# A change to a kernel

A Trainium2 kernel in Tile for eight cores. Each change is traced through the code before it is run; then its result is given, and at the end why.

## The inputs

From the reference program:

~~~python
D_MODEL = 1024
BATCH = 1
SEQ = 512
DEPTH = 2
HEAD_DIM = 64
SSD_WIDTH = D_MODEL // 2
SSD_HEADS = SSD_WIDTH // HEAD_DIM
SSD_GROUPS = 2
SSD_STATE = 128
SSD_CONV = 4
SSD_CHUNK = 128
SSD_CONV_DIM = SSD_WIDTH + 2 * SSD_GROUPS * SSD_STATE
SB_WIDTH = D_MODEL // 4
SB_HEADS = SB_WIDTH // HEAD_DIM
SB_BLOCK = 128
NSA_WIDTH = D_MODEL // 4
NSA_HEADS = NSA_WIDTH // HEAD_DIM
CMP_LEN = 32
CMP_STRIDE = 16
SEL_BLOCK = 64
SEL_TOPK = 16
WINDOW = 512
NSA_QBLOCK = 128
FORCE_SCORE = 1e9
MIX_WIDTH = SSD_WIDTH + SB_WIDTH + NSA_WIDTH
ROT_DIM = HEAD_DIM // 4
ROPE_THETA = 500000.0
PEER_HEADS = 8
N_KEYS = 128
N_EXPERTS = N_KEYS * N_KEYS
PEER_TOPK = 16
PEER_QDIM = 256
PEER_TOKEN_BLOCK = 128
NORM_EPS = 1e-6
IN_SIZES = (SSD_WIDTH, SSD_CONV_DIM, SSD_HEADS, 3 * SB_WIDTH, NSA_WIDTH, 6 * HEAD_DIM, 3 * NSA_HEADS)
IN_DIM = sum(IN_SIZES)
IN_SPLITS = tuple(sum(IN_SIZES[:i + 1]) for i in range(len(IN_SIZES) - 1))
kernel_name = "hybrid_ssd_stickbreak_nsa_peer"
def setup_float32(seed: int = 0) -> dict:
    key = jax.random.key(0)
    ks = jax.random.split(key, 24)
    L, D = DEPTH, D_MODEL
    nrm = lambda k, shape, scale: jax.random.normal(k, shape, jnp.float32) * scale
    dt0 = jnp.exp(jax.random.uniform(ks[5], (L, SSD_HEADS), jnp.float32, math.log(1e-3), math.log(1e-1)))
    return {
        "x": nrm(ks[0], (BATCH, SEQ, D), 1.0),
        "norm1_w": 1.0 + nrm(ks[1], (L, D), 0.02),
        "w_in": nrm(ks[2], (L, D, IN_DIM), D ** -0.5),
        "conv_w": nrm(ks[3], (L, SSD_CONV, SSD_CONV_DIM), SSD_CONV ** -0.5),
        "conv_b": nrm(ks[4], (L, SSD_CONV_DIM), 0.02),
        "dt_bias": dt0 + jnp.log(-jnp.expm1(-dt0)),
        "a_log": jnp.log(jax.random.uniform(ks[6], (L, SSD_HEADS), jnp.float32, 1.0, 16.0)),
        "d_skip": 1.0 + nrm(ks[7], (L, SSD_HEADS), 0.02),
        "ssd_norm_w": 1.0 + nrm(ks[8], (L, SSD_WIDTH), 0.02),
        "sb_out_w": 1.0 + nrm(ks[9], (L, SB_WIDTH), 0.02),
        "nsa_q_norm_w": 1.0 + nrm(ks[10], (L, HEAD_DIM), 0.02),
        "nsa_k_norm_w": 1.0 + nrm(ks[11], (L, 3, HEAD_DIM), 0.02),
        "nsa_cmp_pos": nrm(ks[12], (L, 2, CMP_LEN, HEAD_DIM), 0.1),
        "nsa_cmp_w": nrm(ks[13], (L, 2, CMP_LEN * HEAD_DIM, HEAD_DIM), (CMP_LEN * HEAD_DIM) ** -0.5),
        "nsa_out_w": 1.0 + nrm(ks[14], (L, NSA_WIDTH), 0.02),
        "w_out": nrm(ks[15], (L, MIX_WIDTH, D), MIX_WIDTH ** -0.5),
        "norm2_w": 1.0 + nrm(ks[16], (L, D), 0.02),
        "peer_w_q": nrm(ks[17], (L, D, PEER_HEADS * PEER_QDIM), D ** -0.5),
        "peer_sub_keys": nrm(ks[18], (L, 2, N_KEYS, PEER_QDIM // 2), (PEER_QDIM // 2) ** -0.5),
        "peer_u": nrm(ks[19], (L, N_EXPERTS, D), D ** -0.5),
        "peer_v": nrm(ks[20], (L, N_EXPERTS, D), (PEER_HEADS * PEER_TOPK) ** -0.5),
    }
def setup_float32(seed=0):
    import zlib
    import numpy as np
    out = dict(_drawn_inputs(seed))
    spreads = {}
    factors = {'conv_b': 2.833,
     'd_skip': 6.479,
     'ssd_norm_w': 3.981,
     'sb_out_w': 5.266,
     'nsa_q_norm_w': 5.759,
     'nsa_k_norm_w': 6.968,
     'nsa_out_w': 5.031,
     'norm2_w': 8.0}
    for name, (base, spread) in spreads.items():
        noise = np.random.default_rng([zlib.crc32(name.encode()), seed]).standard_normal(out[name].shape)
        drawn = base * np.exp(spread * noise) if base else spread * noise
        out[name] = __import__('jax').numpy.asarray(drawn.astype(out[name].dtype))
    for name, factor in factors.items():
        out[name] = (out[name] * factor).astype(out[name].dtype)
    return out
def setup_inputs():
    return {k: jnp.asarray(v).astype(jnp.bfloat16) for k, v in setup_float32(0).items()}
~~~

## The kernel

This version passes the check below. Parts that the changes do not touch are left out, as marked.

~~~python
from contextlib import ExitStack
import ml_dtypes
import numpy as np
import concourse.bass as bass
from concourse import mybir
F32 = mybir.dt.float32
F16 = mybir.dt.float16
BF16 = mybir.dt.bfloat16
U32 = mybir.dt.uint32
ACT = mybir.ActivationFunctionType
ALU = mybir.AluOpType
AX = mybir.AxisListType.X
GROUPS = [list(range(8))]
DEPTH = 2
NEG = -1.0e30
EIGHT = ("core_a", "core_b", "hbm")
def input_shard_spec():
    return {
        "x": (None, EIGHT, None),
        "dt_bias": (None, EIGHT),
        "a_log": (None, EIGHT),
        "d_skip": (None, EIGHT),
        "peer_u": (None, EIGHT, None),
        "peer_v": (None, EIGHT, None),
    }
def _tables():
# ... lines 27 to 42 left out
    i16 = np.broadcast_to(np.tile(np.arange(16), 16)[None, :], (128, 256))
    half = np.concatenate([iota, negtri, sel.reshape(128, 256), i16], 1)
    full = np.concatenate([tri, dmask, kcs], 1)
    pm, pq = [], []
    for p in range(2):
        ta = 64 * (i // 32) + 32 * p + i % 32
        tb = ta + 256
        k = np.arange(512)
        na = np.where(k[None, :256] <= ta[:, None], 0.0, NEG)
        nb = np.where(k[None, :] <= tb[:, None], 0.0, NEG)
        cend = np.arange(32) * 16 + 31
        cend[31] = 1 << 20
# ... lines 55 to 58 left out
        for kb in range(4):
            kk = kb * 128 + i
            if kb < 2:
                cols.append(kk[:, None] < ta[None, :])
            cols.append(kk[:, None] < tb[None, :])
        sm = np.concatenate(cols, 1).astype(np.float64)
        pm.append(np.concatenate([na, nb, ca, cb, np.where(sm > 0, 0.0, NEG), sm], 1))
        pq.append(np.concatenate([cs[ta], cs[tb], av], 1))
    return (ident.astype(np.float16), half.astype(np.float16), full.astype(np.float32),
            np.stack(pm).astype(ml_dtypes.bfloat16), np.stack(pq).astype(np.float32))
def kernel(tc, ins, outs):
# ... lines 70 to 80 left out
    V, S, G, T = nc.vector, nc.scalar, nc.gpsimd, nc.tensor
    dma = nc.sync.dma_start
    with tc.sbuf_pool(name="const", bufs=1) as cp, tc.sbuf_pool(name="w", bufs=1) as wp, \
            tc.psum_pool(name="ps", bufs=8) as pp, ExitStack() as es:
        def after(inst, on, sync=True):
            cls = mybir.DependencyClass.Sync if sync else mybir.DependencyClass.NoSync
            tc.add_manual_dep(inst.ins, on.ins.name, mybir.DependencyInfo(cls, mybir.DependencyReason.DATA), reason="issue order")
            return inst
        def psf(name="ps"):
            return pp.tile([128, 512], F32, name=name, tag="ps")
        def psh(dt=F16, name="ps"):
            return pp.tile([128, 1024], dt, name=name, tag="ps")
        tp_cm = tc.sbuf_pool(name="mix0", bufs=1)
        tp = tp_cm.__enter__()
        x = cp.tile([64, 1024], F32, name="x")
        xb = tp.tile([64, 1024], BF16, name="xb")
        dma(out=xb[:], in_=ins["x"][0, :, :])
        identh = cp.tile([128, 128], F16, name="identh")
        dma(out=identh[:], in_=id_d[:, :])
        nwl = tp.tile([32, 128], BF16, name="nwl")
        dma(out=nwl[0:16, :], in_=ins["norm1_w"][:, :].rearrange("l (k p) -> (l k) p", p=128))
        dma(out=nwl[16:32, :], in_=ins["norm2_w"][:, :].rearrange("l (k p) -> (l k) p", p=128))
        eps = cp.tile([128, 1], F32, name="eps")
        identb = cp.tile([128, 128], BF16, name="identb")
        NLE = "natural_log_exp_and_others"
        first_tab = S.preload_act_table_set(NLE)
        G.memset(eps[:], 1e-6)
        V.tensor_copy(identb[:], identh[:])
        V.tensor_copy(x[:], xb[:])
        def transposed(src, rows, cols, name, dt=F32):
            pt = psh(BF16)
            T.transpose(pt[0:cols, 0:rows], src, identb[0:rows, 0:rows])
            o = cp.tile([cols, rows], dt, name=name)
            S.copy(o[:], pt[0:cols, 0:rows])
            return o
        nwT = transposed(nwl[:], 32, 128, "nwT")
        def rstd(out, ssq, n, bias=None):
            S.activation(out, ssq, ACT.Ln, bias=eps[0:out.shape[0], :], scale=1.0 / n)
            S.activation(out, out, ACT.Exp, scale=-0.5)
        def w8(name, tag, bufs=1):
            return wp.tile([128, 4096], BF16, name=name, tag=tag, bufs=bufs)
        gather = {}
        def norm_gather(pool, wcol, name, xin):
            sq = pool.tile([64, 1024], BF16, name=name + "sq", tag="k2", bufs=2)
            ssq = pool.tile([64, 1], F32, name=name + "ss")
            S.activation(sq[:], xin[:], ACT.Square, accum_out=ssq[:])
            rs = pool.tile([64, 1], F32, name=name + "rs")
            rstd(rs[:], ssq[:], 1024)
            hh = pool.tile([64, 1024], F16, name=name + "h", tag="k2", bufs=2)
            V.tensor_scalar(hh[:], xin[:], rs[:], None, ALU.mult)
            pt = psh()
            for k in range(8):
                T.transpose(pt[:, 64 * k:64 * k + 64], hh[:, 128 * k:128 * k + 128], identh[0:64, 0:64])
            mine = pool.tile([128, 8, 64], F16, name=name + "m")
            gather[name] = V.tensor_tensor(mine[:], pt[:, 0:512].rearrange("p (k t) -> p k t", k=8),
                            nwT[:, wcol:wcol + 8].unsqueeze(2).to_broadcast([128, 8, 64]), ALU.mult)
            ha = wp.tile([128, 8, 8, 64], F16, name=name + "a", tag="ha", bufs=1)
            with tc.collective(replica_groups=GROUPS, shared_outs=[ha[:]], sems=1) as cc:
                (recv,) = cc.sems
                n = cc.remote_dma_broadcast_einops(ha[:], mine[:], remote_sem=recv, repeat="R p k t -> S p k R t")
                cc.wait_inc(recv, n, acquire=[ha[:]])
            return mine, ha
        wset = {}
        def load_in(l):
            win = ins["w_in"][l, :, :].rearrange("(k p) n -> p k n", p=128)
            wN = wp.tile([128, 8, 516], BF16, name=f"wN{l}", tag="wN", bufs=1)
            for (o, n, src) in [(0, 384, 2568), (384, 64, hd * 64 + 2056), (448, 1, pid + 1536), (449, 64, hd * 64 + 2312),
                                (513, 3, hd * 3 + 2952)]:
                dma(out=wN[:, :, o:o + n], in_=win[:, :, bass.ds(src, n)])
            wset[l] = [None, wN, None]
        def load_in2(l, on=None):
            win = ins["w_in"][l, :, :].rearrange("(k p) n -> p k n", p=128)
            wTv = w8(f"wT{l}", "wT")[:].rearrange("p (k n) -> p k n", k=8)
            for (o, n, src) in [(128, 128, grp * 128 + 1024), (256, 128, grp * 128 + 1280), (0, 64, pid * 64 + 512),
                                (64, 64, pid * 64), (384, 64, hd * 64 + 1800), (448, 64, hd * 64 + 1544)]:
                d = dma(out=wTv[:, :, o:o + n], in_=win[:, :, bass.ds(src, n)])
                if on is not None:
                    after(d, on)
            wset[l][0] = wTv
        def load_cmp(l):
            cw = wp.tile([128, 32, 64], BF16, name=f"cw{l}", tag="cw", bufs=1)
            for kv in range(2):
                dma(out=cw[64 * kv:64 * kv + 64, :, :], in_=ins["nsa_cmp_w"][l, kv, :, :].rearrange("(i d) e -> d i e", d=64))
            wset[l][2] = cw
        def load_out(l, on):
            wo = [w8(f"wo{l}{q}", f"wo{q}") for q in range(2)]
            wod = ins["w_out"][l, :, :].rearrange("(b d) n -> d b n", d=64)
            for q in range(2):
                for hf in range(2):
                    after(dma(out=wo[q][64 * hf:64 * hf + 64, :].rearrange("p (b n) -> p b n", b=4),
                        in_=wod[:, 8 * hf + 4 * q:8 * hf + 4 * q + 4, :]), on)
            def wov(half, b, n0):
                return wo[b // 4][64 * half:64 * half + 64, (b % 4) * 1024 + n0:(b % 4) * 1024 + n0 + 512]
            return wov
        def load_u(l):
            UT = [w8(f"UT{l}{q}", f"U{q}") for q in range(4)]
            for q in range(4):
                dma(out=UT[q][:].rearrange("p (a d) -> p a d", a=4),
                    in_=ins["peer_u"][l, 512 * q:512 * q + 512, :].rearrange("(a p) d -> p a d", p=128))
            return UT
        def transpose_u(UT, i0, i1):
            for i in range(i0, i1):
                u = UT[i // 4][:, 1024 * (i % 4):1024 * (i % 4) + 1024]
                pt = psh(BF16)
                for k in range(8):
                    T.transpose(pt[:, 128 * k:128 * k + 128], u[:, 128 * k:128 * k + 128], identb[:])
                (V.tensor_copy if i % 2 == 0 else S.copy)(u, pt[:])
        load_in(0)
        _, ha = norm_gather(tp, 0, "n10", xb)
        load_in2(0, gather["n10"])
        tf = cp.tile([128, tf_np.shape[1]], F32, name="tf")
        dma(out=tf[:], in_=tf_d[:, :])
        th = cp.tile([128, th_np.shape[1]], F16, name="th")
        pmb = cp.tile([128, pm_np.shape[2]], BF16, name="pmb")
        pq = cp.tile([128, pq_np.shape[2]], F32, name="pq")
        cvl = tp.tile([10, 320], BF16, name="cvl")
# ... lines 197 to 202 left out
        scl = tp.tile([128, 3, DEPTH], BF16, name="scl")
# ... lines 204 to 208 left out
        qkwb = tp.tile([128, DEPTH, 4, 64], BF16, name="qkwb")
        dma(out=qkwb[:, :, 0, :], in_=ins["nsa_q_norm_w"][:, :].partition_broadcast(128))
        dma(out=qkwb[:, :, 1:4, :], in_=ins["nsa_k_norm_w"][:, :, :].partition_broadcast(128))
        posl = tp.tile([32, DEPTH, 128], BF16, name="posl")
        dma(out=posl[:].rearrange("i l (v d) -> i (l v) d", v=2), in_=ins["nsa_cmp_pos"][:, :, :, :].rearrange("l v i d -> i (l v) d"))
        ynl = tp.tile([16, 128], BF16, name="ynl")
# ... lines 215 to 217 left out
        skl = tp.tile([128, DEPTH * 2, 128], BF16, name="skl")
# ... lines 219 to 225 left out
        i16 = th[:, 512:768].rearrange("p (k a) -> p k a", k=16)
# ... lines 227 to 232 left out
        negones = cp.tile([128, 128], F16, name="negones")
        ones32 = cp.tile([128, 128], F32, name="ones32")
        onesb = cp.tile([128, 128], BF16, name="onesb")
# ... lines 236 to 239 left out
        UT = load_u(0)
        for l in range(DEPTH):
# ... lines 242 to 246 left out
            with ExitStack() as ms:
# ... lines 248 to 254 left out
                hq = mp.tile([128, 8, 8, 32], F16, name="hq")
                ihq = V.tensor_copy(hq[:], ha[:, :, :, bass.ds(par * 32, 32)])
                wov = load_out(l, ihq)
                def projT(o, n, rhs, ncol):
                    ps = psf("prT")
                    for k in range(8):
                        T.matmul(ps[0:n, 0:ncol].rearrange("p (r t) -> p r t", r=8), wTv[:, k, o:o + n],
                                 rhs(k), start=(k == 0), stop=(k == 7))
                    return ps
                full = lambda k: ha[:, k, :, :]
                half = lambda k: hq[:, k, :, :]
                nat = mp.tile([128, 4, 452], F16, name="nat")
# ... lines 267 to 271 left out
                qn = mp.tile([128, 2, 67], F32, name="qn")
# ... lines 273 to 279 left out
                sz = mp.tile([64, 512], F16, name="sz")
                for q, (o, n) in enumerate([(0, 128), (128, 128), (256, 128)]):
                    ps = projT(o, n, full, 512)
                    nch = 64 if q == 0 else 128
                    pad = mp.tile([nch, 516], F16, name=f"pad{q}")
# ... lines 285 to 290 left out
                sbk = mp.tile([64, 512], F16, name="sbk")
                V.tensor_copy(sbk[:], psk[0:64, :])
                psqq = projT(448, 64, half, 256)
                sbq = mp.tile([64, 256], F16, name="sbq")
                V.tensor_scalar(sbq[:], psqq[0:64, 0:256], 0.125, None, ALU.mult)
                if l == 0:
# ... lines 297 to 300 left out
                            diag = cp.tile([128, DEPTH * 3 * 4, 128], BF16, name="diag")
# ... lines 302 to 310 left out
                            scf = cp.tile([128, 3, DEPTH], F32, name="scf")
                            G.tensor_copy(scf[:], scl[:])
                            aneg = cp.tile([128, DEPTH], F32, name="aneg")
                            S.activation(aneg[:], scf[:, 1, :], ACT.Exp)
                            G.tensor_scalar(aneg[:], aneg[:], -1.0, None, ALU.mult)
                            iotax = cp.tile([128, 128, 8], F16, name="iotax")
                            G.tensor_copy(iotax[:], iotah.unsqueeze(2).to_broadcast([128, 128, 8]))
                            posT = [transposed(posl[:, m, :], 32, 128, f"posT{m}") for m in range(DEPTH)]
                            qkw = cp.tile([128, DEPTH, 4, 64], F32, name="qkw")
                            G.tensor_copy(qkw[:], qkwb[:])
                            ynT = transposed(ynl[:], 16, 128, "ynT")
                            skT = cp.tile([128, DEPTH * 2, 128], BF16, name="skT")
# ... lines 323 to 326 left out
                dt = mp.tile([128, 4], F32, name="dt")
                dtm = mp.tile([128, 4], F32, name="dtm")
# ... lines 329 to 333 left out
                Ad = mp.tile([128, 8], F32, name="Ad")
# ... lines 335 to 338 left out
                kall = mp.tile([128, 4, 3, 64], F16, name="kall")
                kin = nat[:, :, 128:384].rearrange("p i (b c d) -> p i b c d", b=2, c=2)[:, :, :, 0, :]
                sqk = mp.tile([128, 4, 2, 64], F32, name="sqk")
                V.tensor_tensor(sqk[:], kin, kin, ALU.mult)
                ssk = mp.tile([128, 10], F32, name="ssk")
                V.reduce_sum(ssk[:, 0:8], sqk[:].rearrange("p i b d -> p (i b) d"), axis=AX)
                sqq = mp.tile([128, 2, 64], F32, name="sqq")
                V.tensor_tensor(sqq[:], qn[:, :, 0:64], qn[:, :, 0:64], ALU.mult)
                V.reduce_sum(ssk[:, 8:10], sqq[:], axis=AX)
                rk = mp.tile([128, 10], F32, name="rk")
# ... lines 349 to 354 left out
                qf = mp.tile([128, 2, 64], F32, name="qf")
                for a in range(2):
                    V.scalar_tensor_tensor(qf[:, a, :], qn[:, a, 0:64], rk[:, 8 + a:9 + a], qkw[:, l, 0, :], ALU.mult, ALU.mult)
                sg = mp.tile([128, 2, 3], F32, name="sg")
                S.activation(sg[:], qn[:, :, 64:67], ACT.Exp, scale=-1.0)
                conv, silus = [], []
                for q in range(3):
# ... lines 362 to 366 left out
                    cvo = mp.tile([nch, 512], F16, name=f"cvo{q}")
# ... lines 368 to 382 left out
                ncs = mp.tile([128, 4], F32, name="ncs")
                V.tensor_scalar(ncs[:], csc[:, 0:4], -1.0, None, ALU.mult)
                csd = mp.tile([128, 4, 128], F32, name="csd", tag="f2")
# ... lines 386 to 390 left out
                X = mp.tile([128, 4, 64], F16, name="X")
# ... lines 392 to 394 left out
                for i in range(4):
                    n = 512 - 128 * i
                    L = mp.tile([128, 512], F32, name="L", tag="k2", bufs=2)
# ... lines 398 to 402 left out
                    M = mp.tile([128, 512], F16, name="M", bufs=2)
                    V.tensor_tensor(M[:, 0:n], cb[:, 0:n], L[:, 0:n], ALU.mult)
                    T.matmul(yps[0:64, 128 * i:512], X[:, i, :], M[:, 0:n], start=(i == 0), stop=(i == 3))
                send = mp.tile([128, 8, 64], F16, name="send")
                yv = mp.tile([64, 512], F32, name="yv", tag="f2")
                V.scalar_tensor_tensor(yv[:], xs[:], scf[0:64, 2, l:l + 1], yps[0:64, :], ALU.mult, ALU.add)
                V.tensor_tensor(send[0:64].rearrange("p s t -> p (s t)"), yv[:], sz[:], ALU.mult)
                cols = [(0, 0, 256), (256, 0, 256), (512, 128, 256), (640, 128, 256)]
                def zmm(b0, b1, close):
                    for kb in range(4):
                        o, q0, q1 = cols[kb]
                        t = b0 if kb < 2 else b1
                        oo = o % 512
                        T.matmul(t[:, oo:oo + q1 - q0], sbk[:, 128 * kb:128 * kb + 128], sbq[:, q0:q1],
                                 start=True, stop=close)
                z0, z1 = psf("z0"), psf("z1")
                zmm(z0, z1, True)
                za = mp.tile([128, 768], F32, name="za")
                sp = mp.tile([128, 768], F16, name="sp")
# ... lines 422 to 441 left out
                wv = mp.tile([128, 768], F16, name="wv")
# ... lines 443 to 450 left out
                def rope(dst, src, cs, n, m):
# ... lines 452 to 455 left out
                    t1 = mp.tile(shp, F32, name=f"rt1{n}")
                    t2 = mp.tile(shp, F32, name=f"rt2{n}")
                    t3 = mp.tile(shp, F32, name=f"rt3{n}")
                    t4 = mp.tile(shp, F32, name=f"rt4{n}")
# ... lines 460 to 466 left out
                kh = mp.tile([128, 4, 4, 64], F16, name="kh", tag="h2")
                kr = mp.tile([128, 4, 3, 64], F16, name="kr")
# ... lines 469 to 472 left out
                qh = mp.tile([128, 2, 2, 64], F16, name="qh")
# ... lines 474 to 483 left out
                kswT = mp.tile([128, 512], F16, name="kswT")
                kcvT = mp.tile([128, 528], F16, name="kcvT")
                qT = mp.tile([128, 256], F16, name="qT")
# ... lines 487 to 490 left out
                kcp = mp.tile([128, 32, 32], F16, name="kcp", tag="h2")
# ... lines 492 to 500 left out
                vcm = mp.tile([128, 64], F16, name="vcm")
                G.memset(vcm[:], 0.0)
                V.tensor_copy(vcm[0:32, :], vcps[0:32, 0:64])
                kcs_sq = mp.tile([32, 64], F32, name="kcs_sq")
                ssc = mp.tile([32, 1], F32, name="ssc")
                S.activation(kcs_sq[:], kcps[0:32, 0:64], ACT.Square, accum_out=ssc[:])
                rsc = mp.tile([32, 1], F32, name="rsc")
                rstd(rsc[:], ssc[:], 64)
                kcm = mp.tile([32, 64], F16, name="kcm")
                V.scalar_tensor_tensor(kcm[:], kcps[0:32, 0:64], rsc[:], qkw[0:32, l, 1, :], ALU.mult, ALU.mult)
                ptc = psh()
                T.transpose(ptc[0:64, 0:32], kcm[:], identh[0:32, 0:32])
                kcT = mp.tile([64, 32], F16, name="kcT")
                V.tensor_copy(kcT[:], ptc[0:64, 0:32])
                mx = mp.tile([128, 6], F32, name="mx")
                ll = mp.tile([128, 6], F32, name="ll")
                sA0, sA1, sB0, sB1 = psf("sA0"), psf("sA1"), psf("sB0"), psf("sB1")
                for b, (sA, sB) in enumerate([(sA0, sB0), (sA1, sB1)]):
                    r = slice(64 * b, 64 * b + 64)
                    T.matmul(sA[:, 0:256], qT[r, 0:128], kswT[r, 0:256], start=True, stop=True)
                    T.matmul(sB[:], qT[r, 128:256], kswT[r, :], start=True, stop=True)
                for a in range(2):
                    T.matmul(sA0[:, 256 + 32 * a:288 + 32 * a], qT[0:64, 128 * a:128 * a + 128], kcT[:], start=True, stop=True)
                sm = mp.tile([128, 1600], F32, name="sm")
                ph = mp.tile([128, 1600], F16, name="ph")
# ... lines 526 to 528 left out
                for q, (src, msk, o, n) in enumerate(lay):
                    V.tensor_tensor(sm[:, o:o + n], src, msk, ALU.add)
                    V.reduce_max(mx[:, q:q + 1], sm[:, o:o + n], axis=AX, negate=True)
                for q, (src, msk, o, n) in enumerate(lay):
                    S.activation(ph[:, o:o + n], sm[:, o:o + n], ACT.Exp, bias=mx[:, q:q + 1], accum_out=ll[:, q:q + 1])
                V.tensor_scalar(sg[:], sg[:], 1.0, None, ALU.add)
                V.reciprocal(sg[:], sg[:])
                rl = mp.tile([128, 6], F32, name="rl")
# ... lines 537 to 544 left out
                for q in range(8):
                    T.transpose(pt0[:, 128 * q:128 * q + 128], ph[:, 512 + 128 * q:640 + 128 * q], identh[:])
                for q in range(4):
                    T.transpose(pt1[:, 128 * q:128 * q + 128], ph[:, 128 * q:128 * q + 128], identh[:])
                for a in range(2):
                    T.transpose(pt1[0:32, 512 + 128 * a:640 + 128 * a], ph[:, 1536 + 32 * a:1568 + 32 * a], identh[:])
                pTB = mp.tile([128, 2, 4, 128], F16, name="pTB")
                pTA = mp.tile([128, 2, 2, 128], F16, name="pTA")
                pTC = mp.tile([128, 2, 128], F16, name="pTC")
                G.memset(pTC[:], 0.0)
                V.tensor_copy(pTB[:].rearrange("p b k q -> p (b k q)"), pt0[:])
                S.copy(pTA[:].rearrange("p b k q -> p (b k q)"), pt1[:, 0:512])
                V.tensor_copy(pTC[0:32].rearrange("p a q -> p (a q)"), pt1[0:32, 512:768])
                no = psf("no")
                for a, pt_, nk in [(0, pTA, 2), (1, pTB, 4)]:
                    o = no[0:64, 128 * a:128 * a + 128]
                    T.matmul(o, vcm[:], pTC[:, a, :], start=True, stop=False)
                    for b in range(2):
                        for kb in range(nk):
                            T.matmul(o, nat[:, kb, 192 + 128 * b:256 + 128 * b], pt_[:, b, kb, :], start=False, stop=(b == 1 and kb == nk - 1))
                V.tensor_copy(send[64:128, :, 32:64], no[0:64, 0:256].rearrange("p (s t) -> p s t", s=8))
                wq = [w8(f"wq{l}{q}", f"Q{q}") for q in range(4)]
                for q in range(4):
                    after(dma(out=wq[q][:].rearrange("p (k n) -> p k n", k=8),
                              in_=ins["peer_w_q"][l, :, 512 * q:512 * q + 512].rearrange("(k p) n -> p k n", p=128)), ihq)
                transpose_u(UT, 0, 16)
                recv_t = mp.tile([128, 8, 64], F16, name="recv")
                with tc.collective(replica_groups=GROUPS, shared_outs=[recv_t[:]], sems=1) as cc:
                    (rs_,) = cc.sems
                    n = cc.remote_dma_broadcast_einops(recv_t[:], send[:], remote_sem=rs_, rearrange="R p S f -> S p R f")
                    cc.wait_inc(rs_, n, acquire=[recv_t[:]])
                ysq = mp.tile([128, 8, 64], BF16, name="ysq")
                V.tensor_tensor(ysq[:], recv_t[:], recv_t[:], ALU.mult)
                yw = mp.tile([128, 8, 64], F16, name="yw")
                V.tensor_tensor(yw[0:64], recv_t[0:64], ynT[0:64, 8 * l:8 * l + 8].unsqueeze(2).to_broadcast([64, 8, 64]), ALU.mult)
                hi = slice(64, 128)
                ywh = mp.tile([128, 2, 4, 2, 32], F16, name="ywh")
                for q in range(2):
                    V.tensor_tensor(ywh[hi, q],
                                    recv_t[hi, :, 32 * q:32 * q + 32].rearrange("p (h a) t -> p h a t", a=2),
                                    ynT[hi, 8 * q + 4 * l:8 * q + 4 * l + 4].unsqueeze(2).unsqueeze(3).to_broadcast([64, 4, 2, 32]), ALU.mult)
                ssp, ssn, ssm = psf("ssp"), psf("ssn"), psf("ssm")
                for r in range(8):
                    T.matmul(ssp[0:64, 0:64], onesb[0:64, 0:64], ysq[0:64, r, :], start=(r == 0), stop=(r == 7))
                for q, t in enumerate([ssn, ssm]):
                    for hh_ in range(4):
                        T.matmul(t[hi, 0:64].rearrange("p (a t) -> p a t", a=2), onesb[hi, 0:64],
                                 ysq[hi, 2 * hh_:2 * hh_ + 2, 32 * q:32 * q + 32], start=(hh_ == 0), stop=(hh_ == 3))
                rsy = mp.tile([128, 128], F32, name="rsy")
                rstd(rsy[0:64, 0:64], ssp[0:64, 0:64], 512)
                S.activation(rsy[hi, 0:64], ssn[hi, 0:64], ACT.Ln, bias=eps[hi, :], scale=1.0 / 256)
                S.activation(rsy[hi, 64:128], ssm[hi, 0:64], ACT.Ln, bias=eps[hi, :], scale=1.0 / 256)
                S.activation(rsy[hi, :], rsy[hi, :], ACT.Exp, scale=-0.5)
                V.tensor_tensor(yw[0:64], yw[0:64], rsy[0:64, 0:64].unsqueeze(1).to_broadcast([64, 8, 64]), ALU.mult)
                for q in range(2):
                    v4 = ywh[hi, q]
                    V.tensor_tensor(v4, v4, rsy[hi, 64 * q:64 * q + 64].rearrange("p (a t) -> p a t", a=2)
                                    .unsqueeze(1).to_broadcast([64, 4, 2, 32]), ALU.mult)
                for n0 in range(2):
                    ops_, ops2 = psf("op1"), psf("op2")
                    for r in range(8):
                        T.matmul(ops_[0:64, :], yw[0:64, r, :], wov(0, r, 512 * n0), start=(r == 0), stop=(r == 7))
                    for q in range(2):
                        for hh_ in range(4):
                            T.matmul(ops2[0:64, :], ywh[hi, q, hh_].rearrange("p a t -> p (a t)"), wov(1, 4 * q + hh_, 512 * n0),
                                     start=(q == 0 and hh_ == 0), stop=(q == 1 and hh_ == 3))
                    xc = x[:, 512 * n0:512 * n0 + 512]
                    V.tensor_tensor(xc, xc, ops_[0:64, :], ALU.add)
                    V.tensor_tensor(xc, xc, ops2[0:64, :], ALU.add)
            with tc.sbuf_pool(name=f"peer{l}", bufs=1) as ep:
                mine, ha = norm_gather(ep, 16 + 8 * l, f"n2{l}", x)
                qT = ep.tile([128, 16, 64], F16, name="rqT", tag="yr", bufs=2)
                for q in range(2):
                    ps = psf("rq")
                    for m in range(8):
                        cc_ = 8 * q + m
                        for k in range(8):
                            T.matmul(ps[:, 64 * m:64 * m + 64], wq[cc_ // 4][:, k * 512 + (cc_ % 4) * 128:k * 512 + (cc_ % 4) * 128 + 128],
                                     mine[:, k, :], start=(k == 0), stop=(k == 7))
                    S.copy(qT[:, 8 * q:8 * q + 8, :].rearrange("p m t -> p (m t)"), ps[:])
                sc = ep.tile([128, 8, 128], F32, name="sc", tag="c4")
                for b in range(2):
                    ps = psf("rs")
                    for m in range(4):
                        hq_, pp_ = 2 * b + m // 2, m % 2
                        for hh_ in range(2):
                            T.matmul(ps[64 * hh_:64 * hh_ + 64, 128 * m:128 * m + 128], qT[:, (2 * hq_ + hh_) * 2 + pp_, :],
                                     skT[:, 2 * l + pp_, :], start=True, stop=True)
                    S.copy(sc[:, 4 * b:4 * b + 4, :].rearrange("p m k -> p (m k)"), ps[:])
                Vw = [w8(f"V{l}{q}", f"Q{q}") for q in range(4)]
                for q in range(4):
                    dma(out=Vw[q][:].rearrange("p (a d) -> p a d", a=4),
                        in_=ins["peer_v"][l, 512 * q:512 * q + 512, :].rearrange("(a p) d -> p a d", p=128))
                gA = ep.tile([128, 16, 8, 64], F16, name="gA")
                for i in range(16):
                    ps = psf("au")
                    for k in range(8):
                        T.matmul(ps[:].rearrange("p (r t) -> p r t", r=8),
                                 UT[i // 4][:, (i % 4) * 1024 + 128 * k:(i % 4) * 1024 + 128 * k + 128],
                                 ha[:, k, :, :], start=(k == 0), stop=(k == 7))
                    S.copy(gA[:, i].rearrange("p r t -> p (r t)"), ps[:])
                v16 = ep.tile([128, 8, 16], F32, name="v16")
                ix = ep.tile([128, 8, 16], U32, name="ix")
                sc2 = ep.tile([128, 2, 128], F32, name="sc2")
                def top16(vals, idx, src, tmp):
                    V.max(vals[:, 0:8], src)
                    V.max_index(idx[:, 0:8], vals[:, 0:8], src)
                    V.match_replace(tmp, vals[:, 0:8], src, -3.0e38)
                    V.max(vals[:, 8:16], tmp)
                    V.max_index(idx[:, 8:16], vals[:, 8:16], tmp)
                for m in range(8):
                    top16(v16[:, m, :], ix[:, m, :], sc[:, m, :], sc2[:, m % 2, :])
                cand = ep.tile([128, 4, 256], F32, name="cand", tag="c4")
                v4 = v16[:].rearrange("p (h b) a -> p h b a", b=2)
                V.tensor_tensor(cand[:].rearrange("p h (a b) -> p h a b", a=16),
                                v4[:, :, 0, :].unsqueeze(3).to_broadcast([128, 4, 16, 16]),
                                v4[:, :, 1, :].unsqueeze(2).to_broadcast([128, 4, 16, 16]), ALU.add)
                cvv = ep.tile([128, 4, 16], F32, name="cvv")
                ci = ep.tile([128, 4, 16], U32, name="ci")
                cand2 = ep.tile([128, 2, 256], F32, name="cand2")
                for q in range(4):
                    top16(cvv[:, q, :], ci[:, q, :], cand[:, q, :], cand2[:, q % 2, :])
                ge = ep.tile([128, 4, 16], F32, name="ge")
                gs_ = ep.tile([128, 4], F32, name="gsum")
                V.tensor_tensor(ge[:], cvv[:], cvv[:, :, 0:1].to_broadcast([128, 4, 16]), ALU.subtract)
                S.activation(ge[:], ge[:], ACT.Exp)
                V.reduce_sum(gs_[:], ge[:], axis=AX)
                V.reciprocal(gs_[:], gs_[:])
                R3 = ep.tile([128, 3, 64], F16, name="R3")
                V.tensor_tensor(R3[:, 2, :].rearrange("p (h k) -> p h k", h=4), ge[:], gs_[:].unsqueeze(2).to_broadcast([128, 4, 16]), ALU.mult)
                abi = ep.tile([128, 2, 64], U32, name="abi")
                abf = ep.tile([128, 2, 64], F32, name="abf")
                cif = ci[:].rearrange("p h k -> p (h k)")
                V.tensor_scalar(abi[:, 0, :], cif, 4, None, ALU.logical_shift_right)
                V.tensor_scalar(abi[:, 1, :], cif, 15, None, ALU.bitwise_and)
                V.tensor_copy(abf[:], abi[:])
                ixf = ep.tile([128, 4, 2, 16], F32, name="ixf")
                V.tensor_copy(ixf[:].rearrange("p h b a -> p (h b) a"), ix[:])
                eq = ep.tile([128, 4, 16, 16], F32, name="eq", tag="c4")
                R3f = ep.tile([128, 2, 64], F32, name="R3f")
                for b in range(2):
                    for q in range(4):
                        V.tensor_tensor(eq[:, q], abf[:, b, 16 * q:16 * q + 16].unsqueeze(2).to_broadcast([128, 16, 16]), i16, ALU.is_equal)
                    V.tensor_tensor(eq[:], eq[:], ixf[:, :, b, :].unsqueeze(2).to_broadcast([128, 4, 16, 16]), ALU.mult)
                    V.reduce_sum(R3f[:, b, :], eq[:].rearrange("p h k a -> p (h k) a"), axis=AX)
                V.tensor_copy(R3[:, 0:2, :], R3f[:])
                pt = psh()
                for b in range(3):
                    T.transpose(pt[0:64, 128 * b:128 * b + 128], R3[:, b, :], identh[:])
                kid = ep.tile([128, 3, 64], F16, name="kid")
                ptv = pt[0:64, 0:384].rearrange("p (b e t) -> p b e t", b=3, e=2)
                V.tensor_copy(kid[0:64], ptv[:, :, 0, :])
                V.tensor_copy(kid[64:128], ptv[:, :, 1, :])
                if l + 1 < DEPTH:
                    UT = load_u(l + 1)
                grvs, yrs = [None] * 4, [None] * 4
                def scatter(j):
                    gsd = ep.tile([128, 8, 16, 16], F16, name="gsd", bufs=2)
                    for hb in range(2):
                        t0 = 16 * j + 8 * hb
                        o2 = ep.tile([128, 128, 8], F16, name="o2", bufs=2)
                        o1 = ep.tile([128, 128, 8], F16, name="o1", bufs=2)
                        bc = lambda b: kid[:, b, t0:t0 + 8].unsqueeze(1).to_broadcast([128, 128, 8])
                        V.tensor_tensor(o1[:], iotax[:], bc(0), ALU.is_equal)
                        V.tensor_tensor(o2[:], iotax[:], bc(1), ALU.is_equal)
                        V.tensor_tensor(o1[:], o1[:], bc(2), ALU.mult)
                        for tb in range(2):
                            ps = psf("gm")
                            for ti in range(4):
                                T.matmul(ps[:, 128 * ti:128 * ti + 128], o2[:, :, 4 * tb + ti], o1[:, :, 4 * tb + ti], start=True, stop=True)
                            (V.tensor_copy if j == 0 and hb == 1 and tb == 1 else S.copy)(
                                gsd[:, :, :, 8 * hb + 4 * tb:8 * hb + 4 * tb + 4].rearrange("p s i t -> p t s i"),
                                ps[:].rearrange("p (t s i) -> p t s i", t=4, s=8))
                    grv = ep.tile([128, 8, 16, 16], F16, name="grv", bufs=2)
                    with tc.collective(replica_groups=GROUPS, shared_outs=[grv[:]], sems=1) as cc:
                        (rs_,) = cc.sems
                        n = cc.remote_dma_broadcast_einops(grv[:], gsd[:], remote_sem=rs_, rearrange="R p S i t -> S p R i t")
                        cc.wait_inc(rs_, n, acquire=[grv[:]])
                    grvs[j] = grv
                def values(j):
                    W = ep.tile([128, 16, 8, 16], F16, name="W", bufs=2)
                    for q in range(2):
                        V.tensor_tensor(W[:, 8 * q:8 * q + 8], grvs[j][:].rearrange("p r i t -> p i r t")[:, 8 * q:8 * q + 8],
                                        gA[:, 8 * q:8 * q + 8, :, 16 * j:16 * j + 16], ALU.mult)
                    yj = ep.tile([128, 1024], F16, name="yj", tag="k2", bufs=2)
                    for n0 in range(2):
                        ps = psf("vm")
                        for i in range(16):
                            T.matmul(ps[:], W[:, i].rearrange("p r t -> p (r t)"),
                                     Vw[i // 4][:, (i % 4) * 1024 + 512 * n0:(i % 4) * 1024 + 512 * n0 + 512],
                                     start=(i == 0), stop=(i == 15))
                        S.copy(yj[:, 512 * n0:512 * n0 + 512], ps[:])
                    return yj
                def give_back(j, yj):
                    yr = ep.tile([128, 1024], F16, name="yr", tag="yr", bufs=2)
                    with tc.collective(replica_groups=GROUPS, shared_outs=[yr[:]], sems=1) as cc:
                        (rs_,) = cc.sems
                        n = cc.remote_dma_broadcast_einops(yr[:], yj[:], remote_sem=rs_, rearrange="R (S t) d -> S (R t) d")
                        cc.wait_inc(rs_, n, acquire=[yr[:]])
                    yrs[j] = yr
                fin = [psf("fin0"), psf("fin1")]
                def combine(j):
                    for n0 in range(2):
                        T.matmul(fin[n0][0:64, :], selh[:, j, :], yrs[j][:, 512 * n0:512 * n0 + 512], start=(j == 0), stop=(j == 3))
                for j in range(4):
                    gv = gA[:, :, :, 16 * j:16 * j + 16]
                    S.activation(gv, gv, ACT.Gelu)
                S.preload_act_table_set(NLE)
                scatter(0)
                scatter(1)
                y0 = values(0)
# ... lines 756 to 768 left out
                for n0 in range(2):
                    xc = x[:, 512 * n0:512 * n0 + 512]
                    V.tensor_tensor(xc, xc, fin[n0][0:64, :], ALU.add)
        xo = cp.tile([64, 1024], BF16, name="xo")
        V.tensor_copy(xo[:], x[:])
        fp = es.enter_context(tc.sbuf_pool(name="fin", bufs=1))
        xall = fp.tile([64, 8, 1024], BF16, name="xall")
        with tc.collective(replica_groups=GROUPS, shared_outs=[xall[:]], sems=1) as cc:
            (rs_,) = cc.sems
            n = cc.remote_dma_broadcast_einops(xall[:], xo[:], remote_sem=rs_, repeat="R p f -> S p R f")
# ... lines 779 to 781 left out
~~~

## The check

Each version is built for the chip and then run in the instruction-level simulator with its race detector on. The run must end, and the outputs must be finite and agree with the reference within bounds. A version can fail by a data race, a semaphore race, a deadlock, NaN or inf, wrong values, a read of memory that it has not written, or a refusal by the build. The simulator fills memory that was never written with NaN and refuses most reads of bytes that still belong to an earlier tile. Tile gives a tile its slot at its first write; tiles of one tag take their slots in the order in which the code first writes them, while other ready work may be reordered; a deadlock over slots is found when the kernel is built.

## Change 1, to the kernel above

~~~diff
--- before.py
+++ after.py
@@ -12,6 +12,8 @@
 AX = mybir.AxisListType.X
 GROUPS = [list(range(8))]
 DEPTH = 2
+USPLIT = 8
+UKID = 11
 NEG = -1.0e30
 EIGHT = ("core_a", "core_b", "hbm")
 def input_shard_spec():
@@ -614,35 +616,39 @@
             with tc.sbuf_pool(name=f"peer{l}", bufs=1) as ep:
                 mine, ha = norm_gather(ep, 16 + 8 * l, f"n2{l}", x)
                 qT = ep.tile([128, 16, 64], F16, name="rqT", tag="yr", bufs=2)
-                for q in range(2):
+                sc = ep.tile([128, 8, 128], F32, name="sc")
+                for q in range(4):
                     ps = psf("rq")
-                    for m in range(8):
-                        cc_ = 8 * q + m
+                    for m in range(4):
+                        cc_ = 4 * q + m
                         for k in range(8):
-                            T.matmul(ps[:, 64 * m:64 * m + 64], wq[cc_ // 4][:, k * 512 + (cc_ % 4) * 128:k * 512 + (cc_ % 4) * 128 + 128],
+                            T.matmul(ps[:, 64 * m:64 * m + 64], wq[q][:, k * 512 + m * 128:k * 512 + m * 128 + 128],
                                      mine[:, k, :], start=(k == 0), stop=(k == 7))
-                    S.copy(qT[:, 8 * q:8 * q + 8, :].rearrange("p m t -> p (m t)"), ps[:])
-                sc = ep.tile([128, 8, 128], F32, name="sc", tag="c4")
-                for b in range(2):
+                    S.copy(qT[:, 4 * q:4 * q + 4, :].rearrange("p m t -> p (m t)"), ps[:, 0:256])
                     ps = psf("rs")
-                    for m in range(4):
-                        hq_, pp_ = 2 * b + m // 2, m % 2
+                    for pp_ in range(2):
                         for hh_ in range(2):
-                            T.matmul(ps[64 * hh_:64 * hh_ + 64, 128 * m:128 * m + 128], qT[:, (2 * hq_ + hh_) * 2 + pp_, :],
+                            T.matmul(ps[64 * hh_:64 * hh_ + 64, 128 * pp_:128 * pp_ + 128], qT[:, 4 * q + 2 * hh_ + pp_, :],
                                      skT[:, 2 * l + pp_, :], start=True, stop=True)
-                    S.copy(sc[:, 4 * b:4 * b + 4, :].rearrange("p m k -> p (m k)"), ps[:])
+                    S.copy(sc[:, 2 * q:2 * q + 2, :].rearrange("p m k -> p (m k)"), ps[:, 0:256])
                 Vw = [w8(f"V{l}{q}", f"Q{q}") for q in range(4)]
                 for q in range(4):
                     dma(out=Vw[q][:].rearrange("p (a d) -> p a d", a=4),
                         in_=ins["peer_v"][l, 512 * q:512 * q + 512, :].rearrange("(a p) d -> p a d", p=128))
                 gA = ep.tile([128, 16, 8, 64], F16, name="gA")
-                for i in range(16):
+                first_u, gcopy = [], []
+                def expert_in(i, **kw):
                     ps = psf("au")
                     for k in range(8):
-                        T.matmul(ps[:].rearrange("p (r t) -> p r t", r=8),
-                                 UT[i // 4][:, (i % 4) * 1024 + 128 * k:(i % 4) * 1024 + 128 * k + 128],
-                                 ha[:, k, :, :], start=(k == 0), stop=(k == 7))
-                    S.copy(gA[:, i].rearrange("p r t -> p (r t)"), ps[:])
+                        mm = T.matmul(ps[:].rearrange("p (r t) -> p r t", r=8),
+                                      UT[i // 4][:, (i % 4) * 1024 + 128 * k:(i % 4) * 1024 + 128 * k + 128],
+                                      ha[:, k, :, :], start=(k == 0), stop=(k == 7))
+                        if k == 0:
+                            first_u.append(mm)
+                    dst = gA[:, i].rearrange("p r t -> p (r t)")
+                    gcopy.append(S.copy(dst, ps[:]) if i < USPLIT else S.activation(dst, ps[:], ACT.Gelu))
+                for i in range(UKID):
+                    expert_in(i)
                 v16 = ep.tile([128, 8, 16], F32, name="v16")
                 ix = ep.tile([128, 8, 16], U32, name="ix")
                 sc2 = ep.tile([128, 2, 128], F32, name="sc2")
@@ -654,47 +660,75 @@
                     V.max_index(idx[:, 8:16], vals[:, 8:16], tmp)
                 for m in range(8):
                     top16(v16[:, m, :], ix[:, m, :], sc[:, m, :], sc2[:, m % 2, :])
-                cand = ep.tile([128, 4, 256], F32, name="cand", tag="c4")
+                cand = ep.tile([128, 4, 84], F32, name="cand")
                 v4 = v16[:].rearrange("p (h b) a -> p h b a", b=2)
-                V.tensor_tensor(cand[:].rearrange("p h (a b) -> p h a b", a=16),
-                                v4[:, :, 0, :].unsqueeze(3).to_broadcast([128, 4, 16, 16]),
-                                v4[:, :, 1, :].unsqueeze(2).to_broadcast([128, 4, 16, 16]), ALU.add)
+                for (o, a0, na, nb) in [(0, 0, 1, 16), (16, 1, 2, 8), (32, 3, 13, 4)]:
+                    V.tensor_tensor(cand[:, :, o:o + na * nb].rearrange("p h (a b) -> p h a b", a=na),
+                                    v4[:, :, 0, a0:a0 + na].unsqueeze(3).to_broadcast([128, 4, na, nb]),
+                                    v4[:, :, 1, 0:nb].unsqueeze(2).to_broadcast([128, 4, na, nb]), ALU.add)
                 cvv = ep.tile([128, 4, 16], F32, name="cvv")
                 ci = ep.tile([128, 4, 16], U32, name="ci")
-                cand2 = ep.tile([128, 2, 256], F32, name="cand2")
+                cand2 = ep.tile([128, 2, 84], F32, name="cand2")
                 for q in range(4):
                     top16(cvv[:, q, :], ci[:, q, :], cand[:, q, :], cand2[:, q % 2, :])
                 ge = ep.tile([128, 4, 16], F32, name="ge")
                 gs_ = ep.tile([128, 4], F32, name="gsum")
                 V.tensor_tensor(ge[:], cvv[:], cvv[:, :, 0:1].to_broadcast([128, 4, 16]), ALU.subtract)
-                S.activation(ge[:], ge[:], ACT.Exp)
+                ige = S.activation(ge[:], ge[:], ACT.Exp)
+                after(ige, gcopy[USPLIT - 2], sync=False)
+                tab = S.preload_act_table_set("gelu_and_others")
+                after(tab, ige, sync=False)
                 V.reduce_sum(gs_[:], ge[:], axis=AX)
                 V.reciprocal(gs_[:], gs_[:])
                 R3 = ep.tile([128, 3, 64], F16, name="R3")
                 V.tensor_tensor(R3[:, 2, :].rearrange("p (h k) -> p h k", h=4), ge[:], gs_[:].unsqueeze(2).to_broadcast([128, 4, 16]), ALU.mult)
-                abi = ep.tile([128, 2, 64], U32, name="abi")
-                abf = ep.tile([128, 2, 64], F32, name="abf")
                 cif = ci[:].rearrange("p h k -> p (h k)")
-                V.tensor_scalar(abi[:, 0, :], cif, 4, None, ALU.logical_shift_right)
-                V.tensor_scalar(abi[:, 1, :], cif, 15, None, ALU.bitwise_and)
-                V.tensor_copy(abf[:], abi[:])
-                ixf = ep.tile([128, 4, 2, 16], F32, name="ixf")
-                V.tensor_copy(ixf[:].rearrange("p h b a -> p (h b) a"), ix[:])
-                eq = ep.tile([128, 4, 16, 16], F32, name="eq", tag="c4")
-                R3f = ep.tile([128, 2, 64], F32, name="R3f")
-                for b in range(2):
-                    for q in range(4):
-                        V.tensor_tensor(eq[:, q], abf[:, b, 16 * q:16 * q + 16].unsqueeze(2).to_broadcast([128, 16, 16]), i16, ALU.is_equal)
-                    V.tensor_tensor(eq[:], eq[:], ixf[:, :, b, :].unsqueeze(2).to_broadcast([128, 4, 16, 16]), ALU.mult)
-                    V.reduce_sum(R3f[:, b, :], eq[:].rearrange("p h k a -> p (h k) a"), axis=AX)
-                V.tensor_copy(R3[:, 0:2, :], R3f[:])
+                abi = ep.tile([128, 64], U32, name="abi")
+                abw = ep.tile([128, 6, 64], F32, name="abw")
+                abf = ep.tile([128, 2, 64], F16, name="abf")
+                V.tensor_scalar(abi[:], cif, 2, None, ALU.logical_shift_right)
+                V.tensor_copy(abw[:, 1, :], cif)
+                V.tensor_copy(abw[:, 0, :], abi[:])
+                r_, pos_, s4, a0, u8, t2 = [abw[:, i, :] for i in range(6)]
+                V.tensor_scalar(s4, r_, 4.0, None, ALU.is_ge)
+                V.scalar_tensor_tensor(u8, r_, 8.0, r_, ALU.is_ge, ALU.mult)
+                V.scalar_tensor_tensor(a0, r_, 6.0, s4, ALU.is_ge, ALU.add)
+                V.scalar_tensor_tensor(abf[:, 0, :], r_, -5.0, a0, ALU.add, ALU.max)
+                V.tensor_tensor(s4, s4, a0, ALU.add)
+                V.scalar_tensor_tensor(t2, s4, 2.0, u8, ALU.mult, ALU.max)
+                V.scalar_tensor_tensor(abf[:, 1, :], t2, -4.0, pos_, ALU.mult, ALU.add)
+                ixf = ep.tile([128, 2, 4, 16], F16, name="ixf")
+                V.tensor_copy(ixf[:], ix[:].rearrange("p (h b) a -> p b h a", b=2))
+                eq = ep.tile([128, 128, 16], F16, name="eq", tag="W", bufs=2)
+                e2 = ep.tile([128, 128, 8], F16, name="e2")
+                e4 = ep.tile([128, 128, 4], F16, name="e4")
+                V.tensor_tensor(eq[:], abf[:].rearrange("p b k -> p (b k)").unsqueeze(2).to_broadcast([128, 128, 16]),
+                                i16[:, 0:1, :].to_broadcast([128, 128, 16]), ALU.is_equal)
+                eqv = eq[:].rearrange("p (g k) a -> p g k a", g=8)
+                V.tensor_tensor(eqv, eqv, ixf[:].rearrange("p b h a -> p (b h) a").unsqueeze(2).to_broadcast([128, 8, 16, 16]), ALU.mult)
+                V.tensor_tensor(e2[:], eq[:, :, 0:8], eq[:, :, 8:16], ALU.add)
+                V.tensor_tensor(e4[:], e2[:, :, 0:4], e2[:, :, 4:8], ALU.add)
+                with nc.allow_low_precision("integers below 128 are exact"):
+                    V.reduce_sum(R3[:, 0:2, :].rearrange("p b k -> p (b k)"), e4[:], axis=AX)
                 pt = psh()
                 for b in range(3):
-                    T.transpose(pt[0:64, 128 * b:128 * b + 128], R3[:, b, :], identh[:])
+                    ikt = T.transpose(pt[0:64, 128 * b:128 * b + 128], R3[:, b, :], identh[:])
                 kid = ep.tile([128, 3, 64], F16, name="kid")
                 ptv = pt[0:64, 0:384].rearrange("p (b e t) -> p b e t", b=3, e=2)
                 V.tensor_copy(kid[0:64], ptv[:, :, 0, :])
                 V.tensor_copy(kid[64:128], ptv[:, :, 1, :])
+                for i in range(UKID, 16):
+                    expert_in(i)
+                    after(first_u[i], ikt, sync=False)
+                for c_ in gcopy[USPLIT:]:
+                    after(c_, tab, sync=False)
+                for i in range(0, USPLIT, 2):
+                    gv = gA[:, i:i + 2].rearrange("p i r t -> p (i r t)")
+                    c_ = S.activation(gv, gv, ACT.Gelu)
+                    after(c_, gcopy[min(15, USPLIT + 2 + i)], sync=False)
+                tab = S.preload_act_table_set(NLE)
+                after(tab, c_, sync=False)
+                after(tab, gcopy[15], sync=False)
                 if l + 1 < DEPTH:
                     UT = load_u(l + 1)
                 grvs, yrs = [None] * 4, [None] * 4
@@ -722,7 +756,7 @@
                         cc.wait_inc(rs_, n, acquire=[grv[:]])
                     grvs[j] = grv
                 def values(j):
-                    W = ep.tile([128, 16, 8, 16], F16, name="W", bufs=2)
+                    W = ep.tile([128, 16, 8, 16], F16, name="W", tag="W", bufs=2)
                     for q in range(2):
                         V.tensor_tensor(W[:, 8 * q:8 * q + 8], grvs[j][:].rearrange("p r i t -> p i r t")[:, 8 * q:8 * q + 8],
                                         gA[:, 8 * q:8 * q + 8, :, 16 * j:16 * j + 16], ALU.mult)
@@ -746,10 +780,6 @@
                 def combine(j):
                     for n0 in range(2):
                         T.matmul(fin[n0][0:64, :], selh[:, j, :], yrs[j][:, 512 * n0:512 * n0 + 512], start=(j == 0), stop=(j == 3))
-                for j in range(4):
-                    gv = gA[:, :, :, 16 * j:16 * j + 16]
-                    S.activation(gv, gv, ACT.Gelu)
-                S.preload_act_table_set(NLE)
                 scatter(0)
                 scatter(1)
                 y0 = values(0)
~~~

### Trace

1. The diff in order.
- Constants `USPLIT = 8` and `UKID = 11`.
- Query and score loop: four trips instead of two, half a bank each, with `rq` and `rs` alternating. `sc` leaves tag `c4`.
- Expert input: `expert_in(i)` with the lists `first_u` and `gcopy`. From i = 8 on, Gelu reads PSUM. Trips 0..10 come here, 11..15 later.
- `cand` and `cand2` shrink from 256 to 84 columns, in three blocks.
- `ige`, two table loads and manual NoSync edges.
- New index decode (`abi`, `abw`, `abf`, `ixf`), a one-shot `eq` in tag `W`, then `e2`, `e4` and a low-precision `reduce_sum` into `R3`.
- `W` gets its tag written out. The late Gelu block and its table load are removed.

2. Query loop. Old index `cc_ = 8q+m` selected `wq[cc_//4]`, column block `cc_%4`. New q=0, m=0 gives chunk 0; q=2, m=1 gives chunk 9 = `wq[2]`, block 1; q=3, m=3 gives chunk 15. These match. Each `rq` bank gets columns 0..255 and the copy reads `ps[:, 0:256]`, so no unwritten column is read. Each group closes with k=7 before the next `start`; a cleared written-bit therefore hits only finished sums.

3. Scores. The old index `(2*hq_+hh_)*2+pp_` with `hq_` = q is 4q+2hh+pp, as in the new line. The old target 4b+m equals 2·hq+pp, and the new copy fills `sc[:, 2q:2q+2]`. Both 64-row halves and both 128-column blocks are written before the copy. The trip-3 write to `qT` is 12..15, and its score reads 12..15.

4. Does 84 columns lose a top-16 pair? A pair (a,b), zero-based, can be in the top 16 only if (a+1)(b+1) ≤ 16. For a=0, b<16 is covered by columns 0..15. For a=1, b<8 and a=2, b<5 sit in columns 16..31 with b<8. For a≥3, b<4 sits in 32 + 13·4 = 84. Nothing is lost, and order by (a,b) is kept. The broadcast operands have shapes [128,4,1,16], [128,4,2,8] and [128,4,13,4], each matching its output slice.

5. Decode, with r = p>>2.
- p=3: r=0; s4=0, a0=0, a=max(−5,0)=0; t2=0, b=3.
- p=21: r=5; s4=1, a0=1, a=max(0,1)=1; s4 becomes 2, t2=4, b=5.
- p=31: r=7; a0=2, a=2; s4=3, t2=6, b=7.
- p=32: r=8; a=3; t2=max(6,8)=8, b=0.
- p=83: r=20; a=15; t2=20, b=3.
All agree with step 4. `abw` rows 0 and 1 are written before `r_` and `pos_` are read; `s4`, `u8`, `a0` and `t2` are written before use. Values up to 83 are exact in fp32, and up to 15 in F16.

6. One-hot lookup. `i16[:, 0:1, :]` is 0..15, since the table tiles `np.arange(16)`. `abf` flattened is (b, h, k), so `g` = (b h). `ixf` is filled as `p b h a` from `ix` laid out `(h b)`, so group b·4+h receives the right list. One term of 16 is nonzero; the two fold-adds and the sum of four move one integer below 128, exact in F16. `nc.allow_low_precision` encloses the F16 reduction. All inputs start at partition 0, so the Vector engine's cross-quadrant hang condition in the Trainium skill is not met.

7. Edges: is there a cycle? `gcopy[8..10]` must follow `tab`; `tab` follows `ige`; `ige` follows `gcopy[6]` and needs `cvv`. `cvv` descends from `cand`, `v16` and `sc`, none of which need `gcopy[8]`. `tab` is traced later than `gcopy[8]`, but the manual edge is drawn at compile time and the graph stays acyclic. Lists have eleven entries at `gcopy[USPLIT - 2]`, so the index exists; all sixteen exist at `gcopy[15]`. The Gelu pairs follow gcopy 10, 12, 14 and 15.

8. PSUM slots, eight. `au0`..`au7` are freed by plain copies. `au8`..`au10` stay held until `tab`, three slots. `pt`, the next tile of the tag, needs one of the five others and is reached from Vector work only. `au11`..`au15` follow `ikt` and then use freed slots. `fin0` and `fin1` get slots only at `combine`. No ring of waits forms.

9. Ordering of data. NoSync edges join ACT to ACT or PE to PE; the true dependences (PSUM read, in-place `gA` Gelu after its copy, `values` reading `gA`) remain tracked by tile. Might a Gelu meet the NLE table? `gcopy[13]` is not explicitly before the second load, and the Trainium skill on ScalarE says the back end normally places a load before any activation needing one; the cost would be time. `expert_in` reads `UT` and `ha` by name, but all sixteen calls precede `UT = load_u(l + 1)`, and the tag-`U` slot waits for the last reader.

10. Tag `W`: `eq` is 128·16·2 = 4096 bytes, `W` is 16·8·16·2 = 4096. `eq` is first written before `W0`; its last reader is the `e2` add, so its slot frees for `W1`.

11. Space. Out: `c4` 4096, `cand2` 2048, four tiles of 512: 8192. In: `sc` 4096, `cand` 1344, `cand2` 672, `abi` 256, `abw` 1536, `abf` 256, `ixf` 256, `e2` 2048, `e4` 1024: 11488. Growth is 3296 bytes. Pool `w` is 8256+8192+4096+16384+32768+32768+8192 = 110656; the peer pool is about 61024 + 11488; printed const tiles add roughly 26 to 28 KB. That approaches 210 KB of about 212992 bytes, but some const tiles and table widths are left out, so the total cannot be closed. It is a real residual risk without proof of overflow.

12. Weighing. Index arithmetic, coverage, edges and slots all close. The riskiest new access is the held `au8..10` against `pt`, closed by five free slots at that point and by `after(tab, ige, sync=False)` having no PSUM ancestor among them. The chief remaining doubt is SBUF space at build. The forecast is a pass.

Verdict before the run: it passes the check (chance of passing: 77 in 100).

### Result

The version passed the check.

## Why change 1 passed

A near version deadlocked:

~~~text
concourse.bass_interp.DeadlockException: Deadlock detected!
Tile UT12_1504 (needed by I-1508, InstDMACopy from kernel.py::179) is waiting for a slot of tag 'U2' of pool 'w' (bufs=1); all of that tag's slots are held by UT02_210.
Tile UT13_1505 (needed by I-1509, InstDMACopy from kernel.py::179) is waiting for a slot of tag 'U3' of pool 'w' (bufs=1); all of that tag's slots are held by UT03_211.
If the tiles on a line above must be live at the same time, raise bufs= for their tag or give some of them another tag.
Core 0, ins I-1339, InstMatmult from kernel.py::642 deadlocked waiting for instruction I-1498, InstMatmult from kernel.py::721 to start in instruction I-1339
[cut]
~~~

From that version to this one (the hunks that bear on the fault; one other is left out):

~~~diff
--- before.py
+++ after.py
@@ -14,4 +14,5 @@
 DEPTH = 2
 USPLIT = 8
+UKID = 11
 NEG = -1.0e30
 EIGHT = ("core_a", "core_b", "hbm")
@@ -637,5 +638,5 @@
                 gA = ep.tile([128, 16, 8, 64], F16, name="gA")
                 first_u, gcopy = [], []
-                for i in range(16):
+                def expert_in(i, **kw):
                     ps = psf("au")
                     for k in range(8):
@@ -647,4 +648,6 @@
                     dst = gA[:, i].rearrange("p r t -> p (r t)")
                     gcopy.append(S.copy(dst, ps[:]) if i < USPLIT else S.activation(dst, ps[:], ACT.Gelu))
+                for i in range(UKID):
+                    expert_in(i)
                 v16 = ep.tile([128, 8, 16], F32, name="v16")
                 ix = ep.tile([128, 8, 16], U32, name="ix")
@@ -720,9 +714,20 @@
                 for b in range(3):
                     ikt = T.transpose(pt[0:64, 128 * b:128 * b + 128], R3[:, b, :], identh[:])
-                after(first_u[11], ikt, sync=False)
                 kid = ep.tile([128, 3, 64], F16, name="kid")
                 ptv = pt[0:64, 0:384].rearrange("p (b e t) -> p b e t", b=3, e=2)
                 V.tensor_copy(kid[0:64], ptv[:, :, 0, :])
                 V.tensor_copy(kid[64:128], ptv[:, :, 1, :])
+                for i in range(UKID, 16):
+                    expert_in(i)
+                    after(first_u[i], ikt, sync=False)
+                for c_ in gcopy[USPLIT:]:
+                    after(c_, tab, sync=False)
+                for i in range(0, USPLIT, 2):
+                    gv = gA[:, i:i + 2].rearrange("p i r t -> p (i r t)")
+                    c_ = S.activation(gv, gv, ACT.Gelu)
+                    after(c_, gcopy[min(15, USPLIT + 2 + i)], sync=False)
+                tab = S.preload_act_table_set(NLE)
+                after(tab, c_, sync=False)
+                after(tab, gcopy[15], sync=False)
                 if l + 1 < DEPTH:
                     UT = load_u(l + 1)
~~~

The change could most easily have broken at the delayed expert matmuls. `after(first_u[i], ikt, sync=False)` holds the first matmul of experts 11 to 15 behind the last transpose into `pt`, and both `au` and `pt` take slots of tag `ps`. The rule, given with the check, is that tiles of one tag are first written in the order in which the code writes them.

Here `expert_in(i)` for `range(UKID, 16)` stands after the three transposes. The order is `au0` to `au10`, `pt`, `au11` to `au15`, which agrees with the edge. `au8` to `au10` may keep three of eight slots until `tab`, leaving five.

The near version wrote all sixteen `au` tiles before `pt` and still had `after(first_u[11], ikt, sync=False)`. `au11` waited for `ikt`, while `pt` had to be first written after `au11`: a cycle. The message matches: by the diff's numbering `kernel.py::642` is the expert matmul and `::721` the transpose, and I-1339 waits for I-1498 to start. The `U2` and `U3` lines follow from it: expert 11 reads `UT[2]` and experts 12 to 15 read `UT[3]`, so `UT02_210` and `UT03_211` are never released. That I-1339 is expert 11's first matmul is likely, since the message names no tile for it.

The trace in hindsight. Step 8 decided it: it calls `pt` "the next tile of the tag" and has `au11` to `au15` follow `ikt`. It never tests the edge against the order of first writes, and step 12 credits "five free slots" instead, so the decisive reason is only half stated. Step 8 is false in "reached from Vector work only": `R3` row 2 needs `ge`, which `ige` writes on ScalarE after `gcopy[6]`, and the transposes run on TensorE. No cycle results, since `gcopy[6]` needs only `au6`. Step 11's growth recounts correctly (11488 − 8192 = 3296), and so does pool `w`, but its "about 61024" is 1024 bytes short: the other printed peer tiles come to 62048 with 32-byte rounding. Its total also rested on left-out constants; the pass settles that the build found space. Step 9 leaned on the back end for table loads; the simulator pass leaves that open for the chip.

To carry over. When a manual edge delays work that first writes a tile, check that the instruction it waits for does not itself need a later-written tile of the same tag; here the delayed matmuls had to come after the transposes in the code.
